# A change to a kernel

A Trainium2 kernel in raw Bass. Each change is traced through the code before it is run; then its result is given, and at the end why.

## The inputs

From the reference program:

~~~python
D_MODEL = 1024
BATCH = 1
SEQ = 512
DEPTH = 1
EPS = 1e-6
A_HEADS = 4
A_DK = 48
A_DV = 96
A_LOWRANK = 16
A_GATE_TAU = 16.0
A_CHUNK = 64
B_HEADS = 6
B_HEAD_DIM = 64
IDX_HEADS = 4
IDX_DIM = 32
B_TOPK_MAX = 256
B_QBLOCK = 32
C_HEADS = 6
C_HEAD_DIM = 64
C_PATTERNS = ((128, 1), (512, 4), (2048, 16))
C_QBLOCK = 128
D_WIDTH = 384
D_BLOCKS = 8
D_CONV = 4
D_C = 8.0
REL_BUCKETS = 32
REL_MAX_DIST = 2048
N_SOFTMAX_HEADS = B_HEADS + C_HEADS
N_BRANCH = 4
BRANCH_WIDTH = 384
MOE_GROUPS = 4
MOE_EXPERTS_PER_GROUP = 4
N_EXPERTS = MOE_GROUPS * MOE_EXPERTS_PER_GROUP
MOE_TOPK = 2
MOE_HIDDEN = 512
IN_SPLITS = (A_HEADS * A_DK, A_HEADS * A_DK, A_HEADS * A_DV, A_HEADS * A_DV, A_LOWRANK,
             B_HEADS * B_HEAD_DIM, B_HEADS * B_HEAD_DIM, B_HEADS * B_HEAD_DIM,
             IDX_HEADS * IDX_DIM, IDX_DIM, IDX_HEADS,
             C_HEADS * C_HEAD_DIM, C_HEADS * C_HEAD_DIM, C_HEADS * C_HEAD_DIM,
             D_WIDTH, D_WIDTH)
IN_TOTAL = sum(IN_SPLITS)
~~~

The reference program's inputs, by name, type and shape:

~~~text
x: float32 [1, 512, 1024]
w_in: float32 [1, 1024, 4404]
a_w2: float32 [1, 16, 192]
a_b2: float32 [1, 192]
a_gain: float32 [1, 384]
conv_w: float32 [1, 4, 384]
conv_b: float32 [1, 384]
lru_wr: float32 [1, 8, 48, 48]
lru_br: float32 [1, 384]
lru_wi: float32 [1, 8, 48, 48]
lru_bi: float32 [1, 384]
lru_lambda: float32 [1, 384]
w_gate: float32 [1, 4, 1024, 1024]
b_gate: float32 [1, 4, 1024]
w_branch: float32 [1, 4, 384, 1024]
w_out: float32 [1, 1024, 1024]
rel_bias: float32 [32, 12]
norm1: float32 [1, 1024]
norm2: float32 [1, 1024]
norm_f: float32 [1024]
moe_wrg: float32 [1, 1024, 4]
moe_brg: float32 [1, 4]
moe_wre: float32 [1, 1024, 16]
moe_bre: float32 [1, 16]
moe_wg: float32 [1, 16, 1024, 512]
moe_wu: float32 [1, 16, 1024, 512]
moe_wd: float32 [1, 16, 512, 1024]
~~~

## The kernel

This version passes the check below. Parts that the changes do not touch are left out, as marked.

~~~python
import math
from contextlib import ExitStack
import numpy as np
import concourse.bass as bass
from concourse import mybir
F32 = mybir.dt.float32
F16 = mybir.dt.float16
U32 = mybir.dt.uint32
I32 = mybir.dt.int32
ALU = mybir.AluOpType
ACT = mybir.ActivationFunctionType
AX = mybir.AxisListType
P = 128
T = 512
NT = T // P
D = 1024
KD = D // P
EPS = 1e-6
A_HEADS, A_DK, A_DV, A_RANK, A_TAU, A_CHUNK = 4, 48, 96, 16, 16.0, 64
NCH = T // A_CHUNK
HEADS, HD = 6, 64
IDX_HEADS, IDX_DIM = 4, 32
TOPK = 128
PATTERNS = ((128, 1), (512, 4), (2048, 16))
W = 384
KW = W // P
LRU_BLOCKS = 8
LRU_C = 8.0
BUCKETS, MAX_DIST = 32, 2048
NBR = 4
GROUPS, EPG = 4, 4
NE = GROUPS * EPG
HID = 512
KH = HID // P
CAP = P
CHUNK = 2048
WSCALE = 64.0
HSCALE = 1.0 / 16
W16 = 1024.0
AHEAD = 4
FIRST = 5
LOOK = 6
NEAR = 2
SPLIT_AT = (1, 2, 3, 5, 6)
NOWHERE = 65536
SKEW = 16
STEP = P // SKEW
BIG = -1e30
TAKEN = -3e38
GELU_C = math.sqrt(2.0 / math.pi)
SPLITS = (("aq", 192), ("ak", 192), ("av", 384), ("ag", 384), ("alr", 16), ("bq", 384), ("bk", 384), ("bv", 384),
# ... lines 52 to 57 left out
PROJ = (("iq", "T"), ("ik", "ik"), ("aq0", "pack"), ("dx", "T"), ("dy", "T"), ("aqk", "pad"), ("av", "R"),
        ("ag", "R"), ("bq", "T"), ("bk", "T"), ("bv", "R"), ("cq", "T"), ("ck", "T"), ("cv", "R"))
WIDTH = dict(SPLITS)
CHUNKS, CEND = [], {}
# ... lines 62 to 70 left out
EARLY_M = 2
# ... lines 72 to 83 left out
NC_ = len(CHUNKS)
CS, CW, CLEN = 4, 5, KD * P
MAIN = (("iq", 1), ("ik", 1), ("aq0", 1), ("dx", 3), ("dy", 3), ("aqk", 3), ("av", 3),
        ("ag", 3), ("bq", 3), ("bk", 3), ("bv", 3), ("cq", 3), ("ck", 3), ("cv", 3), ("oTa", 3),
        ("early", NBR * EARLY_M), ("oTc", 3), ("oTb", 3), ("gate", NBR * (KD - EARLY_M)), ("hgT", 8), ("x2T", 8))
MEND = {}
# ... lines 90 to 107 left out
STEPS = []
# ... lines 109 to 113 left out
def steps_to(kind, e):
    return STEPS.index((kind, e, 1)) + 1
def rel_bucket(dist):
    exact = BUCKETS // 2
    if dist < exact:
        return dist
    big = exact + int(np.float32(np.log(np.float32(dist) / np.float32(exact)) / np.float32(math.log(MAX_DIST / exact))
                                 * np.float32(BUCKETS - exact)))
    return min(big, BUCKETS - 1)
NCST = 3 * P + 20
def constants():
# ... lines 125 to 134 left out
    half[:, P:2 * P] = 1.0
    numbers = np.repeat(np.arange(CAP, dtype=np.float16), NE)[None, :]
    n = T + P
    tab = np.zeros((BUCKETS + 2, n), np.float32)
# ... lines 139 to 151 left out
def build(nc, d, out):
    ctx = ExitStack()
    with ctx:
        sems = {}
        def S(name):
            if name not in sems:
                sems[name] = ctx.enter_context(nc.semaphore(name))
            return sems[name]
        arena = ctx.enter_context(nc.sbuf_tensor("arena", [P, 49292], F32))
        def view(at, *shape):
            n = int(np.prod(shape))
            v = arena[:, at:at + n]
            if len(shape) == 2:
                v = v.rearrange("p (a b) -> p a b", b=shape[1])
            elif len(shape) == 3:
                v = v.rearrange("p (a b c) -> p a b c", b=shape[1], c=shape[2])
            return v
# ... lines 169 to 173 left out
        XS = 13312
# ... lines 175 to 179 left out
        QKB = 17408
        bd = view(QKB, 2, KW, W)
        bqT, bkT = view(QKB, KW, T), view(QKB + 1536, KW, T)
        CVR = 20480
# ... lines 184 to 186 left out
        AR = 26624
        aqT, akT, av, ag = view(AR, 2, T), view(AR + 1024, 2, T), view(AR + 2048, NT, W), view(AR + 3584, NT, W)
        DR = 31744
# ... lines 190 to 193 left out
        OT = (DR + 1548, AR, AR + 1536, 36364)
# ... lines 195 to 200 left out
        GR = 40076
# ... lines 202 to 217 left out
        EW = [24576, 36864]
# ... lines 219 to 224 left out
        STAGE = [17408, 24576, 29696, 44172, 46220, 26624, 33292, 35340]
        EARLY = 5
        SPLIT = [40076, 42124, 37388, 0, 2048, 6144, 4096]
        NS, NW = len(STAGE), len(SPLIT)
# ... lines 229 to 232 left out
        onehot = view(XS, NT, CHUNK // 2).bitcast(F16)
        onehot_near = view(DR, NT, CAP * NEAR // 2).bitcast(F16).rearrange("p t (c e) -> p t c e", e=NEAR)
        slots = view(32256, CHUNK // 2).bitcast(F16)
        xg = [arena[:, 9216 + D * i:9216 + D * (i + 1)] for i in range(2)]
# ... lines 237 to 244 left out
        def sb(name, shape):
            return ctx.enter_context(nc.sbuf_tensor(name, shape, F32))
        cst = sb("cst", [P, NCST])
        tokid, lower = cst[:, 3 * P:3 * P + 4], cst[:, 3 * P + 4:3 * P + 20]
        cst16 = ctx.enter_context(nc.sbuf_tensor("cst16", [P, 2 * P], F16))
# ... lines 250 to 254 left out
        NROW = 74
# ... lines 256 to 283 left out
        sel16 = ctx.enter_context(nc.sbuf_tensor("sel16", [P, NT, NE], F16))
        selj = sb("selj", [P, 2, NT, NE])
        rank = ctx.enter_context(nc.sbuf_tensor("rank", [P, NT, NE], F16))
        total = sb("total", [P, 2])
        wsel = sb("wsel", [P, 2, NT])
        told = ctx.enter_context(nc.sbuf_tensor("told", [P, NT, 4, NE], F16))
        slotv = sb("slotv", [P, 3, NE])
        slotw = sb("slotw", [P, NE])
        token_of = ctx.enter_context(nc.sbuf_tensor("token_of", [P, NE], U32))
        dense = ctx.enter_context(nc.sbuf_tensor("dense", [1, 1], I32))
        ps = [ctx.enter_context(nc.psum_tensor(f"bank{i}", [P, 512], F32)) for i in range(8)]
# ... lines 295 to 297 left out
        MIXW = 20 + 1 + 1
        block = ctx.enter_context(nc.Block())
        def onehot_views(t):
            return (onehot[:, t, :].rearrange("p (c e) -> p c e", e=NE), slots.rearrange("p (c e) -> p c e", e=NE),
                    rank[:, t, :].unsqueeze(1).to_broadcast([P, P, NE]))
        def landed_count(c):
            return 16 * sum({"branch": 2, "pack": 3}.get(CHUNKS[j][0], 1) for j in range(c % CS, c + 1, CS))
        PACK0 = KD * 2 * A_DK
        def pad_columns(half_):
            return half_.rearrange("p (k a c) -> p k a c", a=2, c=64)
        def split_views(c, halves):
            kind, _, _, width = CHUNKS[c]
            dst, src = halves[c % CW], cstage[c % CS]
            if kind == "ik":
                return (dst.rearrange("p (k h c) -> p k h c", h=IDX_HEADS, c=IDX_DIM),
                        src[:, 0:KD * width].rearrange("p (k c) -> p k c", c=width).unsqueeze(2)
                        .to_broadcast([P, KD, IDX_HEADS, width]))
            if kind in ("pad", "pack"):
                return (dst.rearrange("p (a c) -> p a c", c=64)[:, :, 64 - A_DK:64],
                        src[:, 0:KD * width].rearrange("p (a c) -> p a c", c=A_DK))
            n = 2 * KW * P if kind == "branch" else KD * width
            return dst[:, 0:n], src[:, 0:n]
        def packed_views(c, halves):
            dst, src = pad_columns(halves[c % CW]), cstage[c % CS]
            iw0 = PACK0 + KD * A_RANK
            return ((dst[:, :, 0, 0:A_RANK], src[:, PACK0:iw0].rearrange("p (k n) -> p k n", n=A_RANK)),
                    (dst[:, :, 1, 0:IDX_HEADS], src[:, iw0:iw0 + KD * IDX_HEADS].rearrange("p (k n) -> p k n", n=IDX_HEADS)))
        @block.sync
        def _(sp_):
# ... lines 327 to 348 left out
            def stage_load(c):
                kind, e, hf = STEPS[c]
                if kind == "d":
                    src = d["moe_wd"][0, e].rearrange("(k p) n -> p k n", p=P)[:, 2 * hf:2 * hf + 2, :]
                else:
                    src = d["moe_w" + kind][0, e].rearrange("(k p) n -> p k n", p=P)[:, 4 * hf:4 * hf + 4, :]
                sp_.dma_start(stage[c % NS].rearrange("p (k n) -> p k n", k=src.shape[1]), src
                              ).then_inc(S(f"stage_landed{c % NS}"), 16)
# ... lines 357 to 374 left out
            for t in range(NT):
                sp_.wait_ge(S("x2_ready"), t + 1)
                sp_.dma_start(x2_rows[t * P:(t + 1) * P, :], xs[:, t, :]).then_inc(S("x2_stored"), 16)
            sp_.wait_ge(S("dense_known"), 1)
            over = sp_.value_load(dense[:, :], min_val=0, max_val=1)
            with sp_.If(over):
                for c in range(NS):
# ... lines 382 to 403 left out
        def _(pool):
# ... lines 405 to 444 left out
            pool.wait_ge(S("merge_done"), NBR * EARLY_M)
            pool.dma_start(slots, d["c_slots"].to_broadcast([P, CAP * NE])).then_inc(S("gain2_landed"), 16)
            pool.wait_ge(S("x2_ready"), NT)
            pool.memset(arena[:, 9216:9216 + 2 * D], 0.0).then_inc(S("xg_clear"), 1)
            pool.wait_ge(S("x2_stored"), 16 * NT)
            pool.wait_ge(S("dense_known"), 1)
            over = pool.value_load(dense[:, :], min_val=0, max_val=1)
            with pool.If(over):
                pool.wait_ge(S("x2_stored"), 16 * NT)
# ... lines 454 to 477 left out
        def _(act):
            state = {"main": 0, "step": 0, "chunk": 0}
            def link(ins):
                state["step"] += 1
                ins.then_inc(S("act_step"), 1)
                act.wait_ge(S("act_step"), state["step"])
            def drain_main(fn):
                n = state["main"]
                act.wait_ge(S("main_full"), n + 1)
                fn(main[n % 2]).then_inc(S("main_empty"), 1)
                state["main"] = n + 1
            def csplit(c):
                kind, name, col, width = CHUNKS[c]
                act.wait_ge(S(f"c_landed{c % CS}"), landed_count(c))
                if c >= CW:
                    act.wait_ge(S(USED[c - CW][0]), USED[c - CW][1])
                if kind == "pack":
                    for views in packed_views(c, c_hi):
                        act.activation(*views, ACT.Copy, scale=WSCALE).then_inc(S("pack_hi"), 1)
                act.activation(*split_views(c, c_hi), ACT.Copy, scale=WSCALE).then_inc(S("c_hi_done"), 1)
# ... lines 498 to 511 left out
            def square(t):
                act.wait_ge(S(f"tokens_in{t}"), 16)
                act.activation(view(CVR + D * t, D), xs[:, t, :], ACT.Square,
                               accum_out=stat[:, 0, t:t + 1]).then_inc(S("ss_ready"), 1)
            def root(g):
                act.wait_ge(S("ms_ready"), g + 1)
                act.activation(stat[:, 2, 2 * g:2 * g + 2], stat[:, 1, 2 * g:2 * g + 2], ACT.Sqrt).then_inc(S("rms_ready"), 1)
# ... lines 519 to 530 left out
            def hi_main(dst, **kw):
                n = state["main"]
                act.wait_ge(S("main_full"), n + 1)
                act.activation(dst, main[n % 2][:, :], ACT.Copy, **kw).then_inc(S("main_hi"), 1)
                state["main"] = n + 1
            def tile_out(dst, scale=1.0, rows_=P, n=T):
                c = state["chunk"]
                if c + AHEAD < NC_:
                    csplit(c + AHEAD)
                state["chunk"] = c + 1
                kind = CHUNKS[c][0]
                drain_main(lambda b: act.activation(dst, b[0:rows_, 0:n] if kind != "R" else
                                                    b[:, :].rearrange("p (t c) -> p t c", c=P), ACT.Copy, scale=scale / WSCALE))
            def group_T(dst, scale=1.0):
                for c in range(KW):
                    tile_out(dst[:, c, :], scale)
            def group_R(dst):
                for c in range(KW):
                    tile_out(dst[:, :, c * P:(c + 1) * P])
# ... lines 550 to 641 left out
            def probs(n):
                i = (n // HEADS) % NT
                nk = (i + 1) * P
                act.wait_ge(S("lg_ready"), n + 1)
                if n >= 3:
                    act.wait_ge(S("pT_full"), n - 2)
                if n >= 2 * HEADS and n % HEADS == 0:
                    act.wait_ge(S("rl_ready"), n // HEADS - 1)
                act.activation(pr[n % 3][:, 0:nk], lg[n % 3][:, 0:nk], ACT.Exp, bias=nmx[:, n % 4:n % 4 + 1],
                               accum_out=lsum[:, (n // HEADS) % 2, n % HEADS:n % HEADS + 1]).then_inc(S("p_ready"), 1)
            def ptrans(n):
                i = (n // HEADS) % NT
                nk = (i + 1) * P
                act.wait_ge(S("pT_full"), n + 1)
                if n >= 2:
                    act.wait_ge(S("pT_used"), n - 1)
                act.activation(pT[:, n % 2, 0:nk], aux[n % 2][:, 0:nk], ACT.Copy).then_inc(S("pT_ready"), 1)
            def early_gate(g):
                col = half[:, 8 * (g % NBR) + g // NBR:8 * (g % NBR) + g // NBR + 1]
                drain_main(lambda b: act.activation(gate_early[g], b[:, :], ACT.Tanh, scale=0.5 / WSCALE, bias=col))
                csplit(state["chunk"] + AHEAD)
                state["chunk"] += 1
# ... lines 664 to 675 left out
            def merged_hi(m):
                act.wait_ge(S("merge_done"), NBR * (m + 1))
                act.activation(mh[:, m, :], merged[:, m, :], ACT.Copy, scale=0.5 / WSCALE).then_inc(S("mh_done"), 1)
# ... lines 679 to 697 left out
            def split(c):
                act.wait_ge(S(f"stage_landed{c % NS}"), 16 * (c // NS + 1))
                if c >= NW:
                    act.wait_ge(S("chunk_used"), c - NW + 1)
                act.activation(w_hi[c % NW], stage[c % NS], ACT.Copy, scale=WSCALE).then_inc(S("hi_done"), 1)
# ... lines 703 to 723 left out
            for t in range(NT):
                act.activation(xs[:, t, :], hg[:, t, :], ACT.Copy, scale=stat[:, 3, t:t + 1]).then_inc(S("x2_ready"), 1)
            act.wait_ge(S("rt_sub"), 1)
            act.activation(rt[:, 2, :, :], rt[:, 1, :, :], ACT.Exp).then_inc(S("rt_exp"), 1)
            act.wait_ge(S("rt_diff"), 1)
            act.activation(rt[:, 9, :, 0], rt[:, 8, :, 0], ACT.Exp).then_inc(S("rt_exp"), 1)
            for c in range(FIRST, NW):
                split(c)
            act.wait_ge(S("dense_known"), 1)
            over = act.value_load(dense[:, :], min_val=0, max_val=1)
            with act.If(over):
                act.wait_ge(S("xg_clear"), 1)
# ... lines 736 to 746 left out
                def x_hi(e):
                    for j in range(2):
                        act.wait_ge(S("xgT_full"), 2 * e + j + 1)
                        if e >= 2:
                            act.wait_ge(S("chunk_used"), steps_to("u", e - 2))
                        act.activation(xgT[e % 2][0][:, 4 * j:4 * j + 4, :].rearrange("p a b -> p (a b)"), ps[6 + j][:, :],
                                       ACT.Copy).then_inc(S("xhi_done"), 1)
# ... lines 754 to 787 left out
            def rms(t):
                act.wait_ge(S("ms_ready"), 4 + t)
                act.activation(stat[:, 2, t:t + 1], stat[:, 1, t:t + 1], ACT.Sqrt).then_inc(S("rms_ready"), 1)
# ... lines 791 to 797 left out
        def _(pe):
            state = {"main": 0, "chunk": 0}
            def main_bank():
                n = state["main"]
                if n >= 2:
                    pe.wait_ge(S("main_empty"), n - 1)
                return main[n % 2]
            def main_full(ins):
                ins.then_inc(S("main_full"), 1)
                state["main"] += 1
            def products(outb, lhs, rhs, first, last_):
                pe.matmul(outb, lhs[0], rhs[0], start=first, stop=False, skip_group_check=True)
                pe.matmul(outb, lhs[0], rhs[1], start=False, stop=False, skip_group_check=True)
                return pe.matmul(outb, lhs[1], rhs[0], start=False, stop=last_, skip_group_check=True)
            def next_chunk():
                c = state["chunk"]
                pe.wait_ge(S("c_split"), c + 1)
                state["chunk"] = c + 1
                return c_hi[c % CW], c_lo[c % CW]
            def tile_T(rows_=P):
                w = [v[:, 0:KD * rows_].rearrange("p (k n) -> p k n", n=rows_) for v in next_chunk()]
                b = main_bank()
                for k in range(KD):
                    last = products(b[0:rows_, :], [v[:, k, :] for v in w], (xh[:, k, :], xl[:, k, :]), k == 0, k == KD - 1)
                main_full(last)
            def rows_tile(b, xs_, width, last_column=False):
                w = [v[:, 0:KD * width].rearrange("p (k n) -> p k n", n=width) for v in next_chunk()]
                for t in range(NT):
                    for k in range(KD):
                        if t == 0 and k == KD - 1 and last_column:
                            pe.wait_ge(S("ml_done"), KD)
                        last = products(b[:, t * width:(t + 1) * width], [v[:, k, t * P:(t + 1) * P] for v in xs_],
                                        [v[:, k, :] for v in w], k == 0, k == KD - 1)
                return last
            def tile_R(width=P):
                main_full(rows_tile(main_bank(), (xh, xl), width))
            def proj_t(n=KW):
                for _ in range(n):
                    tile_T()
            def proj_r():
                for _ in range(KW):
                    tile_R()
# ... lines 840 to 842 left out
            def scaled_transpose(k, t):
                return pe.matmul(ps[k][:, t * P:(t + 1) * P], xs[:, t, k * P:(k + 1) * P], diag[:, t, :], start=True, stop=True)
# ... lines 845 to 939 left out
            def gla_att(t):
                if t >= 1:
                    pe.wait_ge(S("attm_ready"), 2 * t)
                for h in range(A_HEADS):
                    r = slice(64 * (h % 2), 64 * (h % 2) + 64)
                    c0 = (h // 2) * P
                    last = pe.matmul(aux[h % 2][:, c0:c0 + P], kd[r, h // 2, t * P:(t + 1) * P],
                                     aqT[r, h // 2, t * P:(t + 1) * P], start=True, stop=True, skip_group_check=True)
                last.then_inc(S("att_full"), 1)
# ... lines 949 to 975 left out
            def to_T(src):
                for c in range(KW):
                    b = main_bank()
                    for t in range(NT):
                        last = pe.transpose(b[:, t * P:(t + 1) * P], src[:, t, c * P:(c + 1) * P], ident)
                    main_full(last)
            pe.wait_ge(S("oa_ready"), 1)
            to_T(oA)
            def unit(n):
                br, i, h = n // (NT * HEADS), (n // HEADS) % NT, n % HEADS
                q, k, v = ((cqT, ckT, cv), (bqT, bkT, bv))[br]
                return br, i, h, q, k, v
            def logits(n):
                br, i, h, q, k, v = unit(n)
                if n >= 2:
                    pe.wait_ge(S("lg_read"), n - 1)
                r = slice(64 * (h % 2), 64 * (h % 2) + 64)
                pe.matmul(lgb[n % 2][:, 0:(i + 1) * P], q[r, h // 2, i * P:(i + 1) * P], k[r, h // 2, 0:(i + 1) * P],
                          start=True, stop=True).then_inc(S("lg_full"), 1)
            def transp(n):
                br, i, h, q, k, v = unit(n)
                pe.wait_ge(S("p_ready"), n + 1)
                if n >= 2:
                    pe.wait_ge(S("pT_ready"), n - 1)
                for b in range(i + 1):
                    last = pe.transpose(aux[n % 2][:, b * P:(b + 1) * P], pr[n % 3][:, b * P:(b + 1) * P], ident)
                last.then_inc(S("pT_full"), 1)
            def attend(n):
                br, i, h, q, k, v = unit(n)
                pe.wait_ge(S("pT_ready"), n + 1)
                g = n // HEADS
                if h == 0 and g >= 2:
                    pe.wait_ge(S("o_done"), g - 1)
                for b in range(i + 1):
                    last = pe.matmul(ps[6 + g % 2][:, h * HD:(h + 1) * HD], pT[:, n % 2, b * P:(b + 1) * P],
                                     v[:, b, h * HD:(h + 1) * HD], start=(b == 0), stop=(b == i), skip_group_check=True)
                last.then_inc(S("pT_used"), 1)
            units = 2 * NT * HEADS
            pe.wait_ge(S("main_empty"), MEND["cv"])
            pe.wait_ge(S("u_used"), 2)
            pe.wait_ge(S("attm_ready"), 2 * NT)
            pe.wait_ge(S("oa_copied"), 2 * NT)
            step = {"n": 0}
            def early_gates(upto):
                while step["n"] < upto:
                    k = step["n"] % KD
                    if k == 0:
                        step["w"] = [v[:, 0:KD * P].rearrange("p (k n) -> p k n", n=P) for v in next_chunk()]
                        step["bank"] = main_bank()
                    last = products(step["bank"][:, :], [v[:, k, :] for v in step["w"]], (xh[:, k, :], xl[:, k, :]),
                                    k == 0, k == KD - 1)
                    if k == KD - 1:
                        main_full(last)
                    step["n"] += 1
            for n in range(units + 3):
                if n < units:
                    logits(n)
                    early_gates((n + 1) * KD * NBR * EARLY_M // units)
                if 2 <= n <= units + 1:
                    transp(n - 2)
                if n >= 3:
                    attend(n - 3)
            pe.wait_ge(S("o_done"), NT)
            to_T(oR[1])
            pe.wait_ge(S("o_done"), 2 * NT)
            to_T(oR[0])
            pe.wait_ge(S("main_empty"), MEND["oTb"])
            n = 0
            for m in range(KD):
                for b_ in (0, 2):
                    if m >= EARLY_M:
                        proj_t(2)
                    w = [v[:, 0:2 * KW * P].rearrange("p (j k n) -> p j k n", j=2, n=P) for v in next_chunk()]
                    for j in range(2):
                        if n >= 2:
                            pe.wait_ge(S("merge_done"), n - 1)
                        for k in range(KW):
                            last = products(aux[n % 2][:, :], [v[:, j, k, :] for v in w],
                                            (oTh[b_ + j][:, k, :], oTl[b_ + j][:, k, :]), k == 0, k == KW - 1)
                        last.then_inc(S("br_full"), 1)
                        n += 1
            pe.wait_ge(S("ml_done"), KD - 1)
            nr = GROUPS + NE
            pe.wait_ge(S("wr_landed"), 80)
            for m in range(KD + 2):
                if m < KD:
                    if m >= 2:
                        pe.wait_ge(S("h_done"), m - 1)
                    rows_tile(lgb[m % 2], (mh, ml), P, last_column=m == 0).then_inc(S("out_full"), 1)
                if 1 <= m <= KD:
                    pe.wait_ge(S("hg_ready"), m)
                    b = main_bank()
                    for t in range(NT):
                        last = pe.transpose(b[:, t * P:(t + 1) * P], hg[:, t, (m - 1) * P:m * P], ident)
                    main_full(last)
                if m >= 2:
                    k = m - 2
                    pe.wait_ge(S("main_empty"), MEND["gate"] + k + 1)
                    for t in range(NT):
                        last = pe.matmul(ps[6][:, t * nr:(t + 1) * nr], hgT_f[:, k % 2, t * P:(t + 1) * P], wr[:, k, :],
                                         start=(k == 0 and t == 0), stop=(k == KD - 1), skip_group_check=True)
                    last.then_inc(S("hgT_used"), 1)
            pe.wait_ge(S("sel_ready"), 1)
            for t in range(NT):
                for t2 in range(t + 1):
                    pe.matmul(ps[5][:, t * NE:(t + 1) * NE], earlier if t2 == t else allones, sel16[:, t2, :],
                              start=(t2 == 0), stop=(t2 == t))
            for t in range(NT):
                last = pe.matmul(ps[5][:, NT * NE:(NT + 1) * NE], allones, sel16[:, t, :], start=(t == 0), stop=(t == NT - 1))
            last.then_inc(S("rank_full"), 1)
            pe.wait_ge(S("onehot_ready"), 1)
            for e in range(NEAR):
                for t in range(NT):
                    last = pe.matmul(ps[7][:, 2 * e:2 * e + 2], onehot_near[:, t, :, e], told[:, t, 0:2, e],
                                     start=(t == 0), stop=(t == NT - 1))
            last.then_inc(S("token_full"), 1)
            pe.wait_ge(S("dense_known"), 1)
            over = pe.value_load(dense[:, :], min_val=0, max_val=1)
            with pe.If(over):
                for c in range(KD):
                    b = main_bank()
                    for t in range(NT):
                        last = pe.transpose(b[:, t * P:(t + 1) * P], xs[:, t, c * P:(c + 1) * P], ident)
                    main_full(last)
                pe.wait_ge(S("main_empty"), MEND["x2T"])
                n = y = 0
                for e in range(NE):
                    s = e % 2
                    pe.wait_ge(S(f"e_landed{s}"), 48 * (e // 2 + 1))
                    for m in range(KH):
                        if n >= 2:
                            pe.wait_ge(S("hT_ready"), n - 1)
                        for k in range(KD):
                            pe.matmul(ps[n % 2][:, :], wg[s][:, k, m * P:(m + 1) * P], xnT[:, k, :], start=(k == 0), stop=(k == KD - 1))
                        for k in range(KD):
                            last = pe.matmul(ps[2 + n % 2][:, :], wu[s][:, k, m * P:(m + 1) * P], xnT[:, k, :],
                                             start=(k == 0), stop=(k == KD - 1))
                        last.then_inc(S("gu_full"), 1)
                        n += 1
                    pe.wait_ge(S("hT_ready"), n)
                    if e == 0:
                        pe.wait_ge(S("token_read"), 1)
                    for t in range(NT):
                        for hf in range(2):
                            if y >= 4:
                                pe.wait_ge(S("acc_done"), y - 3)
                            for k in range(KH):
                                last = pe.matmul(ps[4 + y % 4][:, :], hT[:, k, t * P:(t + 1) * P], wd[s][:, k, hf * 512:(hf + 1) * 512],
                                                 start=(k == 0), stop=(k == KH - 1))
                            last.then_inc(S("y_full"), 1)
                            y += 1
                    pe.drain().then_inc(S("e_used"), 1)
            with pe.Else():
                def all_tokens():
                    pe.wait_ge(S("onehot_ready"), 1 + NT)
                    for e in range(NE):
                        for t in range(NT):
                            last = pe.matmul(ps[4][:, 4 * e:4 * e + 4], onehot[:, t, :].rearrange("p (c e) -> p e c", e=NE)[:, e, :],
                                             told[:, t, :, e], start=(t == 0), stop=(t == NT - 1))
                    last.then_inc(S("token_full"), 1)
                def x_transposes(e):
                    pe.wait_ge(S(f"xg_landed{e % 2}"), 16 * (e // 2 + 1))
                    if e == 0:
                        pe.wait_ge(S("token_read"), 1)
                    else:
                        pe.wait_ge(S("xlo_done"), 2 * e)
                        pe.wait_ge(S("hlo_done"), e - 1) if e >= 2 else None
                    for j in range(2):
                        for k in range(4):
                            last = pe.transpose(ps[6 + j][:, k * P:(k + 1) * P], xg[e % 2][:, (4 * j + k) * P:(4 * j + k + 1) * P],
                                                ident)
                        last.then_inc(S("xgT_full"), 1)
                def h_transposes(e):
                    pe.wait_ge(S("h_ready"), e + 1)
                    pe.wait_ge(S("xlo_done"), 2 * min(e + 2, NE))
                    for k in range(KH):
                        last = pe.transpose(ps[6][:, k * P:(k + 1) * P], hrow[e % 2][:, k * P:(k + 1) * P], ident)
                    last.then_inc(S("hgT_full"), 1)
                x_transposes(0)
                for c, (kind, e, hf) in enumerate(STEPS):
                    if kind == "u" and not hf and e >= 1:
                        h_transposes(e - 1)
                    if kind == "d" and not hf:
                        if e == NE - 1:
                            h_transposes(e)
                        pe.wait_ge(S("hlo_done"), e + 1)
                        if e >= 1:
                            pe.wait_ge(S("y_out"), 2 * e)
                        else:
                            pe.wait_ge(S("token_read"), 2)
                    if kind == "g" and not hf:
                        pe.wait_ge(S("xlo_done"), 2 * (e + 1))
                        if e >= 2:
                            pe.wait_ge(S("h_ready"), e - 1)
                    pe.wait_ge(S("split_done"), c + 1)
                    if kind == "d":
                        v = [w[c % NW].rearrange("p (k n) -> p k n", k=2) for w in (w_hi, w_lo)]
                        hi, lo = hgT[e % 2]
                        for k in range(2):
                            for j in range(2):
                                cs = slice(512 * j, 512 * (j + 1))
                                last = products(ps[4 + j][:, :], (hi[:, 2 * hf + k, :], lo[:, 2 * hf + k, :]),
                                                (v[0][:, k, cs], v[1][:, k, cs]), hf == 0 and k == 0, hf == 1 and k == 1)
                    else:
                        v = [w[c % NW].rearrange("p (k n) -> p k n", k=4) for w in (w_hi, w_lo)]
                        hi, lo = xgT[e % 2]
                        bank = ps[2 * (e % 2) + (kind == "u")]
                        for k in range(4):
                            last = products(bank[:, :], (hi[:, 4 * hf + k, :], lo[:, 4 * hf + k, :]),
                                            (v[0][:, k, :], v[1][:, k, :]), hf == 0 and k == 0, hf == 1 and k == 3)
# ... lines 1186 to 1191 left out
        def _(dve):
            state = {"chain": "dve_step", "step": 0, "sig": {}, "chunk": 0, "main_hi": 0, "bank": 0}
            def link(ins):
                state["step"] += 1
                ins.then_inc(S(state["chain"]), 1)
                dve.wait_ge(S(state["chain"]), state["step"])
            def new_chain(name, sig):
                state.update(chain=name, step=0, sig=dict(sig))
            def sig(name, ins):
                n = state["sig"][name] = state["sig"].get(name, 0) + 1
                ins.then_inc(S(name), 1)
                dve.wait_ge(S(name), n)
            def tell(name, ins):
                state["sig"][name] = state["sig"].get(name, 0) + 1
                ins.then_inc(S(name), 1)
            ts, tt, stt = dve.tensor_scalar, dve.tensor_tensor, dve.scalar_tensor_tensor
            def flat(v):
                s = v.shape
                if len(s) == 3:
                    return v.rearrange("p a b -> p (a b)")
                return v
# ... lines 1213 to 1242 left out
            def lo_main(lo, hi, scale=1.0):
                n = state["main_hi"] = state["main_hi"] + 1
                dve.wait_ge(S("main_hi"), n)
                ins = stt(lo, main[state["bank"] % 2][:, :], scale, hi, ALU.mult, ALU.subtract)
                state["bank"] += 1
                ins.then_inc(S("main_empty"), 1)
# ... lines 1249 to 1314 left out
            def take_best(i):
                link(dve.max(out=m8[:, :], in_=sel[i]))
                link(dve.match_replace(out=sel[i], in_to_replace=m8[:, :], in_values=sel[i], imm_value=TAKEN))
            def mask_rest(i):
                link(ts(sel[i], sel[i], -2e38, BIG, ALU.is_gt, ALU.mult))
            def topk(i, upto):
                for r in range(TOPK // 8):
                    if r % 3 == 2:
                        advance(min(upto, state["chunk"] + 1))
                    take_best(i)
                mask_rest(i)
# ... lines 1326 to 1417 left out
            def finish(g):
                br, i = g // NT, g % NT
                dve.wait_ge(S("p_ready"), (g + 1) * HEADS)
                sig("rl_ready", dve.reciprocal(rl[:, g % 2, :], lsum[:, g % 2, :]))
                dve.wait_ge(S("pT_used"), (g + 1) * HEADS)
                if g == 0:
                    dve.wait_ge(S("main_empty"), MEND["oTa"])
                tell("o_done", tt(oR[0 if br else 1][:, i, :].rearrange("p (h c) -> p h c", c=HD),
                                 ps[6 + g % 2][:, 0:W].rearrange("p (h c) -> p h c", c=HD),
                                 rl[:, g % 2, :].unsqueeze(2).to_broadcast([P, HEADS, HD]), ALU.mult))
            for n in range(units):
                scores(n)
                if n % 2 == 0 and n < TOPK // 4:
                    take_best(NT - 1)
                    if n == TOPK // 4 - 2:
                        mask_rest(NT - 1)
                if n % HEADS == 3 and n > HEADS:
                    finish(n // HEADS - 1)
                    advance(CEND["cv"] + n // HEADS + AHEAD)
            finish(2 * NT - 1)
            advance(CEND["early"] + AHEAD)
            for k in (2, 1):
                for c in range(KW):
                    lo_main(oTl[k][:, c, :], oTh[k][:, c, :])
            def merged_lo(m):
                dve.wait_ge(S("mh_done"), m + 1)
                sig("ml_done", stt(ml[:, m, :], merged[:, m, :], 0.5 / WSCALE, mh[:, m, :], ALU.mult, ALU.subtract))
            for n in range(NBR * KD):
                m, b_ = n // NBR, n % NBR
                early = m < EARLY_M
                if n < NBR * KD - 2:
                    advance(PAIR0[m, b_ - b_ % 2] + (0 if early else b_ % 2) + AHEAD + 1)
                dve.wait_ge(S("br_full"), n + 1)
                if not early:
                    dve.wait_ge(S("main_empty"), MEND["oTb"] + n - NBR * EARLY_M + 1)
                g_ = gate_early[n] if early else gate_t[:, n % 2, :]
                if b_ == 0:
                    sig("merge_done", stt(merged[:, m, :], g_, 1.0, aux[n % 2][:, :], ALU.add, ALU.mult))
                else:
                    link(stt(gterm, g_, 1.0, aux[n % 2][:, :], ALU.add, ALU.mult))
                    sig("merge_done", tt(merged[:, m, :], merged[:, m, :], gterm, ALU.add))
                if b_ == 2 and m:
                    merged_lo(m - 1)
            merged_lo(KD - 1)
            dve.wait_ge(S("xres_landed"), 16)
            def split(c):
                dve.wait_ge(S("hi_done"), c + 1)
                tell("split_done", stt(w_lo[c % NW], stage[c % NS], WSCALE, w_hi[c % NW], ALU.mult, ALU.subtract))
            dve.wait_ge(S("gain2_landed"), 32)
            link(dve.tensor_copy(told[:, :, 0, :], tokid.unsqueeze(2).to_broadcast([P, NT, NE])))
            link(dve.memset(told[:, :, 1, :], 1.0))
            for m in range(KD):
                advance(CEND["merge"] + m + AHEAD)
                if m - 1 in SPLIT_AT:
                    split(SPLIT_AT.index(m - 1))
                dve.wait_ge(S("out_full"), m + 1)
                h_ = hres[:, :, m * P:(m + 1) * P]
                sig("h_done", stt(h_, lgb[m % 2][:, :].rearrange("p (t c) -> p t c", c=P), 1.0 / WSCALE, h_, ALU.mult, ALU.add))
                tell("hg_ready", tt(hg[:, :, m * P:(m + 1) * P], h_,
                                   gain2[:, m * P:(m + 1) * P].unsqueeze(1).to_broadcast([P, NT, P]), ALU.mult))
            dve.wait_ge(S("ssq_ready"), NT * KD)
            link(dve.tensor_reduce(stat[:, 0, :], ssq[:, :, :], axis=AX.X, op=ALU.add))
            sig("ms_ready", ts(stat[:, 1, :], stat[:, 0, :], 1.0 / D, EPS, ALU.mult, ALU.add))
            dve.wait_ge(S("rms_ready"), 3)
            sig("rstd2_ready", dve.reciprocal(stat[:, 3, :], stat[:, 2, :]))
            dve.wait_ge(S("hgT_used"), KD)
            nr = GROUPS + NE
            v = rlog[:, :, :].rearrange("p t (g e) -> p (t g) e", e=EPG)
            wide = [P, NT * (GROUPS + 1), EPG, EPG]
            other, own = v.unsqueeze(2).to_broadcast(wide), v.unsqueeze(3).to_broadcast(wide)
            ahead, tied = (beat[:, j, :, :].rearrange("p n (i j) -> p n i j", j=EPG) for j in range(2))
            link(tt(rlog[:, :, :], ps[6][:, 0:NT * nr].rearrange("p (t n) -> p t n", n=nr),
                    stat[:, 3, :].unsqueeze(2).to_broadcast([P, NT, nr]), ALU.mult))
            link(tt(rlog[:, :, :], rlog[:, :, :], rbias[:, :].unsqueeze(1).to_broadcast([P, NT, nr]), ALU.add))
            link(tt(tied, other, own, ALU.is_ge))
            link(tt(ahead, other, own, ALU.is_gt))
            link(tt(tied, tied, lower.rearrange("p (i j) -> p i j", j=EPG).unsqueeze(1).to_broadcast(wide), ALU.mult))
            link(tt(ahead, ahead, tied, ALU.max))
            link(dve.tensor_reduce(place[:, 0, :, :, :].rearrange("p t g e -> p (t g) e"), ahead, axis=AX.X, op=ALU.add))
            link(ts(place[:, 1, :, :, :], place[:, 0, :, :, :], 0.5, None, ALU.is_lt))
            link(ts(place[:, 2, :, :, :], place[:, 0, :, :, :], 1.5, None, ALU.is_lt))
            group = place[:, 1, :, 0, :].unsqueeze(3).to_broadcast([P, NT, GROUPS, EPG])
            sig("sel_ready", tt(sel16[:, :, :].rearrange("p t (g e) -> p t g e", e=EPG), place[:, 2, :, 1:, :], group, ALU.mult))
            gl, elog = rlog[:, :, 0:GROUPS], rlog[:, :, GROUPS:]
            def R(i):
                return rt[:, i, :, :]
            def R1(i, j=0):
                return rt[:, i, :, j:j + 1]
            link(dve.tensor_reduce(R1(0), gl, axis=AX.X, op=ALU.max))
            sig("rt_sub", tt(R(1), gl, R1(0).to_broadcast([P, NT, GROUPS]), ALU.subtract))
            dve.wait_ge(S("rank_full"), 1)
            link(dve.tensor_reduce(total[:, 0:1], ps[5][:, NT * NE:(NT + 1) * NE], axis=AX.X, op=ALU.max))
            sig("dense_known", ts(dense[:, :], total[0:1, 0:1], float(CAP), None, ALU.is_gt))
            link(stt(flat(rank[:, :, :]), ps[5][:, 0:NT * NE], 1.0, flat(sel16[:, :, :]), ALU.add, ALU.mult))
            link(ts(rank[:, :, :], rank[:, :, :], -1.0, None, ALU.add))
            sig("onehot_ready", tt(onehot_near, slots.rearrange("p (c e) -> p c e", e=NE)[:, :, 0:NEAR].unsqueeze(1)
                                   .to_broadcast([P, NT, CAP, NEAR]),
                                   rank[:, :, 0:NEAR].unsqueeze(2).to_broadcast([P, NT, CAP, NEAR]), ALU.is_equal))
            link(tt(selj[:, 0, :, :].rearrange("p t (g e) -> p t g e", e=EPG), place[:, 1, :, 1:, :], group, ALU.mult))
            link(tt(selj[:, 1, :, :], sel16[:, :, :], selj[:, 0, :, :], ALU.subtract))
            for j in range(2):
                link(tt(etop[:, j, :, :], elog, selj[:, j, :, :], ALU.mult))
                link(dve.tensor_reduce(R1(7, j), etop[:, j, :, :], axis=AX.X, op=ALU.add))
            sig("rt_diff", tt(R1(8), R1(7, 1), R1(7, 0), ALU.subtract))
            dve.wait_ge(S("token_full"), 1)
            near = ps[7][:, 0:2 * NEAR].rearrange("p (e a) -> p a e", a=2)
            link(ts(slotv[:, 0, 0:NEAR], near[:, 1, :], -float(NOWHERE), float(NOWHERE), ALU.mult, ALU.add))
            link(tt(slotv[:, 1, 0:NEAR], slotv[:, 0, 0:NEAR], near[:, 0, :], ALU.add))
            sig("token_read", dve.tensor_copy(token_of[:, 0:NEAR], slotv[:, 1, 0:NEAR]))
            for c in range(FIRST, NW):
                split(c)
            dve.wait_ge(S("rt_exp"), 2)
            link(dve.tensor_reduce(R1(11), R(2), axis=AX.X, op=ALU.add))
            link(dve.reciprocal(R1(11), R1(11)))
            link(ts(R1(12), R1(9), 1.0, None, ALU.add))
            link(dve.reciprocal(R1(12), R1(12)))
            w1, w2 = wsel[:, 0, :].unsqueeze(2), wsel[:, 1, :].unsqueeze(2)
            link(tt(w1, R1(12), R1(11), ALU.mult))
            link(tt(w2, w1, R1(9), ALU.mult))
            link(tt(selj[:, 0, :, :], selj[:, 0, :, :], w1.to_broadcast([P, NT, NE]), ALU.mult))
            link(tt(selj[:, 1, :, :], selj[:, 1, :, :], w2.to_broadcast([P, NT, NE]), ALU.mult))
            link(tt(gates[:, :, :], selj[:, 0, :, :], selj[:, 1, :, :], ALU.add))
            def ending(add_experts):
                def mean(t):
                    dve.wait_ge(S("ss_ready"), NT + t + 1)
                    sig("ms_ready", ts(stat[:, 1, t:t + 1], stat[:, 0, t:t + 1], 1.0 / D, EPS, ALU.mult, ALU.add))
                def normed(t):
                    dve.wait_ge(S("rms_ready"), 4 + t)
                    link(dve.reciprocal(stat[:, 3, t:t + 1], stat[:, 2, t:t + 1]))
                    if t == 0:
                        dve.wait_ge(S("nf_landed"), 16)
                    sig("y_done", stt(onorm[:, t, :], hres[:, t, :], stat[:, 3, t:t + 1], nf, ALU.mult, ALU.mult))
                for t in range(NT + 2):
                    if t < NT:
                        add_experts(t)
                    if t >= 2:
                        normed(t - 2)
                    if 1 <= t <= NT:
                        mean(t - 1)
            over = dve.value_load(dense[:, :], min_val=0, max_val=1)
            before = dict(state["sig"])
            with dve.If(over):
                new_chain("dve_step_dense", before)
                link(ts(gates[:, :, :], gates[:, :, :], 0.5, None, ALU.mult))
                n = y = 0
                for e in range(NE):
                    for m in range(KH):
                        dve.wait_ge(S("sg_ready"), n + 1)
                        if m == 0 and e >= 1:
                            dve.wait_ge(S("e_used"), e)
                        link(stt(sg[:, n % 2, :], sg[:, n % 2, :], 1.0, ps[n % 2][:, :], ALU.add, ALU.mult))
                        sig("hT_ready", tt(hT[:, m, :], sg[:, n % 2, :], ps[2 + n % 2][:, :], ALU.mult))
                        n += 1
                    for t in range(NT):
                        for hf in range(2):
                            dve.wait_ge(S("y_full"), y + 1)
                            h_ = hres[:, t, hf * 512:(hf + 1) * 512]
                            sig("acc_done", stt(h_, ps[4 + y % 4][:, :], gates[:, t, e:e + 1], h_, ALU.mult, ALU.add))
                            y += 1
                ending(lambda t: sig("moe_done", ts(total[:, 1:2], total[:, 0:1], 1.0, None, ALU.mult)))
            with dve.Else():
                new_chain("dve_step_routed", before)
                def x_lo(e):
                    for j in range(2):
                        dve.wait_ge(S("xhi_done"), 2 * e + j + 1)
                        tell("xlo_done", tt(xgT[e % 2][1][:, 4 * j:4 * j + 4, :].rearrange("p a b -> p (a b)"), ps[6 + j][:, :],
                                           xgT[e % 2][0][:, 4 * j:4 * j + 4, :].rearrange("p a b -> p (a b)"), ALU.subtract))
                def h_lo(e):
                    dve.wait_ge(S("hhi_done"), e + 1)
                    tell("hlo_done", tt(hgT[e % 2][1].rearrange("p a b -> p (a b)"), ps[6][:, :],
                                       hgT[e % 2][0].rearrange("p a b -> p (a b)"), ALU.subtract))
                def all_slots():
                    dve.wait_ge(S("token_full"), 2)
                    got = ps[4][:, 0:4 * NE].rearrange("p (e a) -> p a e", a=4)
                    link(ts(slotv[:, 0, :], got[:, 1, :], -float(NOWHERE), float(NOWHERE), ALU.mult, ALU.add))
                    link(tt(slotv[:, 1, :], slotv[:, 0, :], got[:, 0, :], ALU.add))
                    link(dve.tensor_copy(token_of[:, NEAR:], slotv[:, 1, NEAR:]))
                    link(dve.tensor_copy(slotv[:, 2, :], got[:, 2, :]))
                    sig("token_read", tt(slotv[:, 2, :], slotv[:, 2, :], got[:, 3, :], ALU.add))
                    sig("slotw_ready", ts(slotw[:, :], slotv[:, 2, :], 1.0 / (WSCALE * HSCALE * W16), None, ALU.mult))
                link(ts(gates[:, :, :], gates[:, :, :], W16, None, ALU.mult))
                link(dve.tensor_copy(told[:, :, 2, :], gates[:, :, :]))
                link(tt(told[:, :, 3, :], gates[:, :, :], told[:, :, 2, :], ALU.subtract))
# ... lines 1601 to 1623 left out
                def add_rows(t):
                    dve.wait_ge(S(f"tokens_in{t}"), 32)
                    sig("moe_done", ts(total[:, 1:2], total[:, 0:1], 1.0, None, ALU.mult))
                ending(add_rows)
_INS = ["x", "w_in", "a_w2", "a_b2", "a_gain", "conv_w", "conv_b", "lru_wr", "lru_br", "lru_wi", "lru_bi", "lru_lambda",
        "w_gate", "b_gate", "w_branch", "w_out", "rel_bias", "norm1", "norm2", "norm_f", "moe_wrg", "moe_brg",
        "moe_wre", "moe_bre", "moe_wg", "moe_wu", "moe_wd"]
def kernel(**inputs):
# ... lines 1632 to 1637 left out
    for name, a in given.items():
        arrays[f"in_{name}"] = a
        d[name] = nc.dram_tensor(f"in_{name}", a.shape, mybir.dt.from_np(a.dtype), kind="ExternalInput").ap()
    d["bias_scratch"] = nc.dram_tensor("bias_scratch", (2 * HEADS, P, T + P), F32, kind="Internal").ap()
    d["x2_rows"] = nc.dram_tensor("x2_rows", (T, D), F32, kind="Internal").ap()
    d["y_rows"] = nc.dram_tensor("y_rows", (2 * T, D), F32, kind="Internal").ap()
    out = nc.dram_tensor("out_0", (1, T, D), F32, kind="ExternalOutput").ap()
# ... lines 1645 to 1648 left out
~~~

## The check

Each version is built for the chip and then run in the instruction-level simulator with its race detector on. The run must end, and the outputs must be finite and agree with the reference within bounds. A version can fail by a data race, a semaphore race, a deadlock, NaN or inf, wrong values, a read of memory that it has not written, or a refusal by the build. The simulator fills memory that was never written with NaN and refuses most reads of bytes that still belong to an earlier tile.

## Change 1, to the kernel above

~~~diff
--- before.py
+++ after.py
@@ -1507,7 +1507,7 @@
             sig("rt_sub", tt(R(1), gl, R1(0).to_broadcast([P, NT, GROUPS]), ALU.subtract))
             dve.wait_ge(S("rank_full"), 1)
             link(dve.tensor_reduce(total[:, 0:1], ps[5][:, NT * NE:(NT + 1) * NE], axis=AX.X, op=ALU.max))
-            sig("dense_known", ts(dense[:, :], total[0:1, 0:1], float(CAP), None, ALU.is_gt))
+            sig("dense_known", ts(dense[:, :], total[0:1, 0:1], 10.0, None, ALU.is_gt))
             link(stt(flat(rank[:, :, :]), ps[5][:, 0:NT * NE], 1.0, flat(sel16[:, :, :]), ALU.add, ALU.mult))
             link(ts(rank[:, :, :], rank[:, :, :], -1.0, None, ALU.add))
             sig("onehot_ready", tt(onehot_near, slots.rearrange("p (c e) -> p c e", e=NE)[:, :, 0:NEAR].unsqueeze(1)
~~~

### Trace

1. The diff has one hunk. The second operand of the `ts` that writes `dense` goes from `float(CAP)` = 128.0 to 10.0. It touches `dense` [1,1] I32, `total[0:1, 0:1]` and the signal `dense_known`. No shape, bank or semaphore count changes. The operand is still an fp32 immediate, so legality is unchanged.

2. What value does `dense` take? `sel16` marks places below 1.5 inside the group at place below 0.5, so each token marks 2 experts. 512 tokens give 1024 marks over NE = 16 experts, a mean of 64. `total[:, 0:1]` is the maximum over experts of the count made with `allones`, hence at least 64. 64 > 10, so `dense` = 1 for any input. Every engine takes its `If(over)` branch, and `Else` never runs.

3. Does the dense arithmetic give the right function? The DVE forms `(sg + 1) * ps[n % 2]`, multiplies by `ps[2 + n % 2]`, and scales `gates` by 0.5. That is the tanh form of SiLU, provided `sg` holds tanh(g/2); the ACT line is left out. `gates` is zero for unselected experts, so summing all 16 gives the routed sum with no capacity drop. No value fault appears in the printed lines.

4. Do the PSUM banks close? The dense path writes `ps[4 + y % 4]`, so ps[5] and ps[7] are reused. The ps[7] reads end at `token_read`, and PE has `if e == 0: pe.wait_ge(S("token_read"), 1)`. The ps[5] read in the `rank` line precedes that signal on the DVE; moreover `rank` is linked before `onehot_ready`. Closed. y = 4 waits for `acc_done` 1, and the last y = 127 waits for 124, matching four banks.

5. Do the expert weights fit? Three 4096-word views from 36864 end at 49152, below 49292. The region from 24576 covers `onehot_near` (31744) and `slots` (32256), and the staged weights also overlap. The sync waits that protect these loads are left out, so nothing is concluded there.

6. Which reads come first in the PE dense branch? For c = 0: `b = main_bank()`, then `pe.transpose(b[...], xs[:, t, c * P:(c + 1) * P], ident)` for t = 0..3. These read `xs` in all four row tiles. The writer is ACT: `act.activation(xs[:, t, :], hg[:, t, :], ACT.Copy, scale=stat[:, 3, t:t + 1]).then_inc(S("x2_ready"), 1)`, reaching 4 after t = 3. No `x2_ready` wait stands in the PE branch. Does another wait supply the order?

7. PE's waits before the transposes are `sel_ready` 1, `onehot_ready` 1, `dense_known` 1 and the one in `main_bank()`. With n = MEND["hgT"] at c = 0, the last asks for `main_empty` at n - 1. PE already waited for `MEND["gate"] + k + 1` with k = 7, which is n. Those 8 drains are of hg transposes, and `hgT_used` follows them. They say nothing of the four xs copies.

8. Does the DVE learn of the copies before `dense_known`? The copies need `stat[:, 3]`, the DVE's `rstd2_ready` product. After that the DVE waits for `hgT_used` 8, which is PE's, and `rank_full` 1, also PE's. Its next wait for ACT's later work is `rt_exp` 2, which comes after `token_full` and `token_read`. So neither `sel_ready`, `dense_known` nor `onehot_ready` carries `x2_ready`. `onehot_near` sits at DR and does not touch `xs`, so its signal need not follow the stores either.

9. Does the loop order itself later? At c = 2, `main_bank()` asks for `main_empty` n - 1, that is, a drain of the c = 0 bank. If ACT drains it, that follows the copies in ACT's stream, but it comes after c = 0 and c = 1 have read `xs`. By contrast, the `Else` branch starts with `xg_landed`, a gather by Pool, which has waited for `x2_stored` 64. That chain is what protects the unmodified run and is absent in `If`.

10. Could PE's distance in time serve? The copies take about four times 1.1 µs, while the router runs several DVE ops and two PE rounds, so the values may well be ready. The Trainium skill states that engines run in parallel and synchronize only through semaphores, so lateness is no order.

11. Weighing: the branch switch is certain. The waits shown are satisfiable, and the printed arithmetic is sound. The first fault met is the unordered ACT write and PE read of `xs` at c = 0. Hidden sync and ACT lines could add others but cannot put a wait into PE's printed branch. The forecast is a data race.

Verdict before the run: it fails with a data race (chance of passing: 23 in 100).

### Result

The version failed with a data race.

~~~text
RaceCondition: Single-core race (core 0)
READ(arena) without proper synchronization with prior op WRITE(arena) which is Activation instruction #395, but this READ is only synchronized with Activation instructions through #394.
Prior Instruction I-1789 : ACT Activation wait:S[rstd2_ready]>=1 out=[dt.float32@arena_set+13312:[[49292, 128], [1, 1024]]] in=[dt.float32@arena_set+9216:[[49292, 128], [1, 1024]], 0, dt.float32@stat_set+12:[[16, 128], [1, 1]], 0] func=ActivationFunctionType.Copy  update:S[x2_ready]++1
Current Instruction I-7192 :  PE Matmult wait:S[main_empty]>=84 out=[dt.float32@bank1_set:[[512, 128], [1, 128]]] in=[dt.float32@cst_set:[[404, 128], [1, 128]], dt.float32@arena_set+13312:[[49292, 128], [1, 128]]] start_tensor_calc=True stop_tensor_calc=True is_transpose=True tile_size=(128, 128) tile_position=(0, 0) 
~~~

## Trying a fix

Steps 6 to 8 found this fault. The WRITE is Activation instruction #395, one of the `xs` copies that update `x2_ready`; the READ is I-7192, PE's transpose into bank1 from arena+13312 after `main_empty` 84. PE needs all four copies counted first.

~~~diff
--- before.py
+++ after.py
@@ -1093,4 +1093,5 @@
             over = pe.value_load(dense[:, :], min_val=0, max_val=1)
             with pe.If(over):
+                pe.wait_ge(S("x2_ready"), NT)
                 for c in range(KD):
                     b = main_bank()
~~~

ACT raises `x2_ready` once per row tile, to 4, before it waits for `dense_known`, so the new PE wait is satisfiable and orders all four copies before the first transpose. Nothing else changes the count. The main risk is a second fault in the dense branch: expert weights from 24576 cover `onehot_near` at 31744 and `slots` at 32256, and the waits before those loads are left out. That risk is considerable. Chance of passing: 62 in 100.

The patched version passed the check.

The run confirms that the `x2_ready` wait closes the reported race and that the forecast's feared second fault in the dense branch does not show in this check; the patched version was not run on a chip. The patch cures the fault and keeps the 10.0 threshold. It orders slightly more than the read needs: PE's transpose of row tile 0 now waits for the copies of tiles 1 to 3 too.

## Why change 1 failed

The rule is the Trainium skill's: engines run in parallel and synchronize only through semaphores. A wait for hg drains, or for DVE signals raised without knowledge of the `xs` copies, therefore gives PE no order behind them.

Before the change this read was present in PE's `If(over)` branch, but that branch was not taken; the printed `Else` transposes `xg` instead. A chip could transpose stale rows; whether its timing does so is not run.

The trace in hindsight. The forecast of a data race was right, and step 7 decided it, backed by step 8. If `MEND` accumulates `MAIN`, step 7's n is 85 and its wait 84, matching the message.

Step 8 is false in "Its next wait for ACT's later work is `rt_exp` 2": the `split` loop from `FIRST` first waits for `hi_done` 6, then 7, ahead of `rt_exp`. Both follow `token_read`, so the conclusion holds.

The recounts of 64, `y` = 127 with `acc_done` 124, and 49152 agree. Steps 3 and 5 left doubts over left-out lines (the ACT tanh and the sync loads). The patched version passing shows that neither fails this check once the race is closed. Step 4's bank closure is likewise unchallenged.

To carry over. When a changed threshold makes a fallback branch run, check each engine's reads and writes in that branch for an order behind the other engines' accesses to the same bytes, given by its own waits or carried through another engine's signals; here no wait of PE carried ACT's writes to `xs`.
